# A change to a kernel

A Trainium2 kernel in Tile. Each change is traced through the code before it is run; then its result is given, and at the end why.

## The inputs

From the reference program:

~~~python
D_MODEL = 1024
BATCH = 1
SEQ = 512
DEPTH = 2
MLA_HEADS = 8
MLA_NOPE = 64
MLA_ROPE = 32
MLA_V = 64
Q_LORA = 384
KV_LORA = 256
MLA_WIDTH = MLA_HEADS * MLA_V
DIL_PAIRS = ((128, 1), (512, 4), (2048, 16))
DIL_GROUPS = 3
DIL_HEADS = 8
DIL_HD = 64
DIL_WIDTH = DIL_HEADS * DIL_HD
ROT_DIM = DIL_HD // 4
MIX_WIDTH = MLA_WIDTH + DIL_WIDTH
ROPE_THETA = 500000.0
Q_BLOCK = 128
EPS = 1e-6
IN_SPLITS = (Q_LORA, KV_LORA, MLA_ROPE, MLA_WIDTH, 3 * DIL_GROUPS * DIL_WIDTH, DIL_WIDTH)
IN_WIDTH = Q_LORA + KV_LORA + MLA_ROPE + MLA_WIDTH + 3 * DIL_GROUPS * DIL_WIDTH + DIL_WIDTH
kernel_name = "hymba_mla_dilated_window_encoder"
_drawn_inputs = setup_inputs
def setup_inputs(seed: int = 0) -> dict:
    key = jax.random.key(seed)
    ks = jax.random.split(key, 10)
    f32 = jnp.float32
    x = jax.random.normal(ks[0], (BATCH, SEQ, D_MODEL), f32)
    norm_g = 1.0 + 0.02 * jax.random.normal(ks[1], (DEPTH, D_MODEL), f32)
    w_in = jax.random.normal(ks[2], (DEPTH, D_MODEL, IN_WIDTH), f32) * D_MODEL ** -0.5
    q_norm_g = 1.0 + 0.02 * jax.random.normal(ks[3], (DEPTH, Q_LORA), f32)
    kv_norm_g = 1.0 + 0.02 * jax.random.normal(ks[4], (DEPTH, KV_LORA), f32)
    w_uq = jax.random.normal(ks[5], (DEPTH, Q_LORA, MLA_HEADS * (MLA_NOPE + MLA_ROPE)), f32) * Q_LORA ** -0.5
    w_ukv = jax.random.normal(ks[6], (DEPTH, KV_LORA, MLA_HEADS * (MLA_NOPE + MLA_V)), f32) * KV_LORA ** -0.5
    w_out = jax.random.normal(ks[7], (DEPTH, MIX_WIDTH, D_MODEL), f32) * MIX_WIDTH ** -0.5
    final_g = 1.0 + 0.02 * jax.random.normal(ks[8], (D_MODEL,), f32)
    return {"x": x, "norm_g": norm_g, "w_in": w_in, "q_norm_g": q_norm_g, "kv_norm_g": kv_norm_g,
            "w_uq": w_uq, "w_ukv": w_ukv, "w_out": w_out, "final_g": final_g}
def setup_inputs(seed=0):
    import zlib
    import numpy as np
    out = dict(_drawn_inputs(seed))
    spreads = {}
    factors = {'norm_g': 8.0, 'q_norm_g': 8.0, 'kv_norm_g': 8.0, 'final_g': 2.999}
    for name, (base, spread) in spreads.items():
        noise = np.random.default_rng([zlib.crc32(name.encode()), seed]).standard_normal(out[name].shape)
        drawn = base * np.exp(spread * noise) if base else spread * noise
        out[name] = __import__('jax').numpy.asarray(drawn.astype(out[name].dtype))
    for name, factor in factors.items():
        out[name] = (out[name] * factor).astype(out[name].dtype)
    return out
~~~

## The kernel

This version passes the check below. Parts that the changes do not touch are left out, as marked.

~~~python
from contextlib import ExitStack
import concourse.bass as bass
import concourse.tile as tile
from concourse import bass_utils, mybir
from concourse.masks import make_identity
F32 = mybir.dt.float32
FR = mybir.dt.float32r
AF = mybir.ActivationFunctionType
ALU = mybir.AluOpType
AX = mybir.AxisListType
S = 512
D = 1024
DEPTH = 2
EPS = 1e-6
BIG = -1e30
Q0, KV0, KR0, GA0, DQ0, GB0 = 0, 384, 640, 672, 1184, 5792
NG = 13
AHEAD, RATE, LAG, CAP = 4, 9.0, 3.0, 9.0
STEP = 2
LG, LP, LD, LM, LC, LN = 4.0, 1.5, 6.0, 4.5, 4.0, 5.0
SHUF = [i + 8 if i < 8 else i - 8 if i < 16 else i for i in range(32)]
def forward_order():
    dk = lambda u: [("dqk", u, 0), ("dqk", u, 1)]
    r = [("ckv", 0), ("ckv", 1), ("cq", 0), ("cq", 1), ("cq", 2), ("kr", 0)]
    r += [("v", 0, 0)] + dk(0) + [("mv", 0), ("muk", 0), ("muq", 0)] + dk(1) + [("muq", 1)]
    r += [("v", 1, 0)] + dk(2) + [("muk", 1), ("muq", 2), ("ga", 0)] + dk(3) + [("muq", 3)]
    r += [("v", 2, 0)] + dk(4) + [("ga", 1), ("mv", 1), ("muk", 2), ("muq", 4)] + dk(5) + [("muq", 5), ("gb", 0)]
    r += [("v", 0, 1), ("muk", 3), ("muq", 6), ("ga", 2)] + dk(6) + [("muq", 7), ("gb", 1)] + dk(7) + [("ga", 3)]
    r += [("v", 1, 1)] + dk(8) + dk(9) + [("v", 2, 1)] + dk(10) + dk(11) + [("gb", 2), ("gb", 3)]
    return r
def unit(u):
    return u % 6 // 2, 2 * (u // 6) + u % 2
def plan():
    t = []
    for task in ORDER:
        n = {"v": 4, "mv": 1, "muk": 1, "muq": 1}.get(task[0], 2)
        t += [task + (i,) for i in range(n)]
    for n in range(8):
        t += [("wo", n, i) for i in range(2)]
    return t
ORDER = forward_order()
PLAN = plan()
WCOLS = {"muk": 256, "muq": 384}
def F(a):
    return a.bitcast(F32)
class Weave:
    def __init__(self, rate, cap):
        self.rate, self.cap = rate, cap
        self.done, self.clock = {}, 0.0
    def ready(self, needs, lagged=True):
        return all(n in self.done and (not lagged or self.clock >= self.done[n] + lag) for n, lag in needs)
    def run(self, main, sides):
        main, sides = list(main), [list(s) for s in sides]
        cur, act, after = None, [None] * len(sides), [0.0] * len(sides)
# ... lines 55 to 102 left out
def hybrid_encoder(ctx, tc, xT, wst, gains, tables, masks, out):
    nc = tc.nc
    PSUM = bass.MemoryType.PSUM
    const = ctx.enter_context(tc.tile_pool(name="const", bufs=1))
    sb = ctx.enter_context(tc.tile_pool(name="sb", bufs=1))
    ps = ctx.enter_context(tc.tile_pool(name="ps", bufs=1, space=PSUM))
    dram = ctx.enter_context(tc.tile_pool(name="dram", bufs=1, space=bass.MemoryType.DRAM))
    uid = [0]
    def t(shape, dtype, tag, bufs):
        uid[0] += 1
        return sb.tile(shape, dtype, name=f"{tag}_{uid[0]}", tag=tag, bufs=bufs)
    def hl():
        return t([128, 2, S], FR, "hl", 15)
    def ogt():
        return t([128, S], F32, "og", 6)
    def xl():
        return t([128, S], F32, "xl", 3)
    def tmp():
        return t([128, S], F32, "tmp", 6)
    def sm(n, tag):
        return t([128, n], F32, "sm" + tag, 2)
    def psum(tag, bufs):
        uid[0] += 1
        return ps.tile([128, S], F32, name=f"{tag}_{uid[0]}", tag=tag, bufs=bufs)
    def acc():
        return psum("acc", 3)
    def sco():
        return psum("sco", 2)
    def tra():
        return psum("tra", 2)
    def pvo():
        return psum("pvo", 1)
    ident = const.tile([128, 128], F32, name="ident")
    make_identity(nc, ident)
    ones = const.tile([128, 2], F32, name="ones")
    nc.vector.memset(ones, 1.0)
    gn = const.tile([128, 2 * NG + 8], F32, name="gn")
    nc.sync.dma_start(gn, gains)
    msk = const.tile([128, 768], F32, name="msk")
    csq = const.tile([128, S], F32, name="csq")
    kbd = const.tile([128, 2, 2, S], FR, name="kbd")
    kml = [const.tile([128, 2, S], FR, name=f"kml{i}") for i in range(2)]
    x1d = dram.tile([D, S], F32, name="x1d")
    queue = [(l, i) for l in range(DEPTH) for i in range(len(PLAN))]
    ready = {}
    emitted = [0]
    def prefetch(upto):
        while emitted[0] < min(upto, len(queue)):
            l, i = queue[emitted[0]]
            c = WCOLS.get(PLAN[i][0], 512)
            raw = t([128, 512], F32, "wraw", 3)
            nc.sync.dma_start(raw[:, :c], wst[l * len(PLAN) + i, :, :c])
            w = t([128, 2, 512], FR, "whl", 5)
            nc.scalar.copy(w[:, 0, :c], raw[:, :c])
            nc.vector.tensor_tensor(w[:, 1, :c], raw[:, :c], F(w[:, 0, :c]), op=ALU.subtract)
            ready[(l,) + PLAN[i]] = w
            emitted[0] += 1
    used = [0]
    def weight(*key):
        used[0] += 1
        prefetch(used[0] + AHEAD)
        return ready.pop(key)
    def split(dst_hi, dst_lo, src):
        nc.scalar.copy(dst_hi, src)
        nc.vector.tensor_tensor(dst_lo, src, F(dst_hi), op=ALU.subtract)
    def rsqrt(y, m, n):
        z = sm(16, "z")
        nc.scalar.activation(y, m, AF.Ln)
        nc.scalar.activation(y, y, AF.Exp, scale=-0.5)
        nc.vector.tensor_tensor(z[:, :n], y, y, op=ALU.mult)
        nc.vector.tensor_tensor(z[:, :n], z[:, :n], m, op=ALU.mult)
        nc.vector.tensor_scalar(z[:, :n], z[:, :n], -0.5, 1.5, op0=ALU.mult, op1=ALU.add)
        nc.vector.tensor_tensor(y, y, z[:, :n], op=ALU.mult)
    def bcast(cols):
        b = tra()
        for i in range(4):
            nc.tensor.transpose(b[:, 128 * i:128 * i + 128], cols(i), ident)
        return b
    def triple(a, w, h, first, last):
        nc.tensor.matmul(a, w[:, 0], h[:, 0], start=first, stop=False)
        nc.tensor.matmul(a, w[:, 0], h[:, 1], start=False, stop=False)
        nc.tensor.matmul(a, w[:, 1], h[:, 0], start=False, stop=last)
    def quads(a, w, hs, k0, n):
        for k, hk in enumerate(hs, k0):
            triple(a, w[:, :, 128 * (k % 4):128 * (k % 4) + 128], hk, k == 0, k == n - 1)
        return 0.65 * len(hs)
    def sumsq_cols(sq, both):
        c = tra()
        for i in range(4):
            nc.tensor.matmul(c[:, i:i + 1], sq[:, 128 * i:128 * i + 128], ones[:, 0:1], start=True, stop=True)
        if both:
            for i in range(4):
                nc.tensor.matmul(c[:, 4 + i:5 + i], sq[:, i::4], ones[:, 0:1], start=True, stop=True)
        return c
    class Layer:
        pass
    def add_square(L, x):
        q = tmp()
        nc.scalar.activation(q, x, AF.Square)
        if L.ss is None:
            L.ss = q
        else:
            nc.gpsimd.tensor_tensor(L.ss, L.ss, q, op=ALU.add)
    def take_x(L, k, x):
        hk = hl()
        nc.scalar.mul(hk[:, 0], x, L.g(k))
        nc.vector.scalar_tensor_tensor(hk[:, 1], x, L.g(k), F(hk[:, 0]), op0=ALU.mult, op1=ALU.subtract)
        L.h.append(hk)
        add_square(L, x)
    layers = []
    for l in range(DEPTH):
        L = Layer()
        L.l, L.h, L.ss = l, [], None
        L.g = lambda j, l=l: gn[:, NG * l + j:NG * l + j + 1]
        L.raw, L.lat, L.gate, L.v, L.mv, L.q, L.og, L.st, L.p, L.mla = ({} for _ in range(10))
        L.mo, L.do = [None] * 4, [None] * 4
        layers.append(L)
    Z = Layer()
    Z.ss, Z.x = None, []
    for k in range(8):
        x = ogt() if k < 6 else xl()
        nc.sync.dma_start(x, xT[128 * k:128 * k + 128])
        take_x(layers[0], k, x)
        if k == 1:
            prefetch(2)
    nc.sync.dma_start(csq, tables[3])
    nc.sync.dma_start(msk, masks)
    nc.gpsimd.memset(F(kbd), 0.0)
    def norm(L):
        cols = sumsq_cols(L.ss, True)
        rms = t([128, 8], F32, "rms", 1)
        L.rst = t([128, 8], F32, "rst", 1)
        nc.vector.tensor_scalar(rms, cols[:, 0:8], 1.0 / D, EPS, op0=ALU.mult, op1=ALU.add)
        rsqrt(L.rst, rms, 8)
        L.r2 = t([128, 4], F32, "r2", 1)
        nc.vector.tensor_tensor(L.r2, L.rst[:, 0:4], L.rst[:, 0:4], op=ALU.mult)
        yield 0.0, LN
        L.rb = t([128, S], F32, "rb", 1)
        nc.scalar.copy(L.rb, bcast(lambda i: L.rst[:, i:i + 1].to_broadcast([128, 128])))
        L.cd, L.sd, L.csk = t([128, S], F32, "cd", 1), t([128, S], F32, "sd", 1), tmp()
        for j, tb in enumerate((L.cd, L.sd, L.csk)):
            nc.sync.dma_start(tb, tables[j])
            nc.vector.tensor_tensor(tb, tb, L.rb, op=ALU.mult)
        yield 0.4, LN
    def half_chunks(L, key):
        a = acc()
        for i in range(2):
            w = weight(L.l, *key, i)
            for j in range(0, 4, STEP):
                cost = quads(a, w, L.h[4 * i + j:4 * i + j + STEP], 4 * i + j, 8)
                if i == 0 or j + STEP < 4:
                    yield cost, 0.0
        return a
    def latent_chunk(L, name, c):
        a = yield from half_chunks(L, (name, c))
        r = ogt()
        nc.scalar.copy(r, a)
        q = tmp()
        nc.scalar.activation(q, r, AF.Square)
        if c == 0:
            L.raw[name] = [r]
            L.raw[name, "sq"] = q
        else:
            L.raw[name].append(r)
            s = L.raw[name, "sq"]
            nc.gpsimd.tensor_tensor(s, s, q, op=ALU.add)
        yield 0.65 * STEP, 0.0
    def latent(L, name, n, g0):
        c4 = sumsq_cols(L.raw.pop((name, "sq")), False)
        m = sm(4, "m")
        y = sm(4, "y")
        nc.vector.tensor_tensor(m, c4[:, 0:4], L.r2, op=ALU.mult)
        nc.vector.tensor_scalar(m, m, 1.0 / (128 * n), EPS, op0=ALU.mult, op1=ALU.add)
        rsqrt(y, m, 4)
        nc.vector.tensor_tensor(y, y, L.rst[:, 0:4], op=ALU.mult)
        yield 0.0, LN
        b = bcast(lambda i: y[:, i:i + 1].to_broadcast([128, 128]))
        L.lat[name] = []
        for c, r in enumerate(L.raw.pop(name)):
            f = tmp()
            nc.vector.scalar_tensor_tensor(f, r, L.g(g0 + c), b, op0=ALU.mult, op1=ALU.mult)
            d = hl()
            split(d[:, 0], d[:, 1], f)
            L.lat[name].append(d)
        yield 0.4, LN
    def rope_key(L):
        a = yield from half_chunks(L, ("kr", 0))
        ta, tb = tmp(), tmp()
        nc.vector.tensor_tensor(ta[64:128], a[0:64], L.csk[0:64], op=ALU.mult)
        nc.vector.tensor_tensor(tb[64:128], a[64:128], L.csk[64:128], op=ALU.mult)
        nc.vector.tensor_tensor(ta[64:128], ta[64:128], tb[64:128], op=ALU.add)
        for kt in kml:
            split(kt[64:128, 0], kt[64:128, 1], ta[64:128])
        yield 0.65 * STEP, 0.0
    def gate(L, name, p):
        a = yield from half_chunks(L, (name, p))
        z = tmp()
        nc.vector.tensor_tensor(z, a, L.rb, op=ALU.mult)
        g = t([128, S], F32, "gate", 2)
        nc.scalar.activation(g, z, AF.Tanh, scale=0.5)
        nc.vector.scalar_tensor_tensor(g, g, 1.0, z, op0=ALU.add, op1=ALU.mult)
        L.gate[name, p] = g
        yield 0.65 * STEP, 0.0
    def gated(o, g):
        f = tmp()
        nc.vector.scalar_tensor_tensor(f, o, 0.5, g, op0=ALU.mult, op1=ALU.mult)
        d = hl()
        split(d[:, 0], d[:, 1], f)
        return d
    def merge_rows(bank, o, a, where):
        r, q = slice(64 * a, 64 * a + 64), slice(64 - 64 * a, 128 - 64 * a)
        s2 = tmp()
        nc.scalar.copy(s2[r], bank[q])
        for dst, src in where:
            nc.vector.tensor_tensor(dst(o)[r], src(bank)[r], src(s2)[r], op=ALU.add)
# ... lines 318 to 321 left out
        pt = t([128, 2, S], FR, "pt", 2)
        split(pt[:, 0], pt[:, 1], b)
        return pt
    full = [(lambda o: o, lambda b: b)]
    def mla_values(L, half):
        w = weight(L.l, "mv", half, 0)
        ckv = L.lat["ckv"]
# ... lines 329 to 362 left out
    def mla_scores(L, hd, hq):
# ... lines 364 to 366 left out
        o, lc, nm = L.mla[p]
        q, kt = L.q["m", hd], kml[a]
        for qb in (2 * hq, 2 * hq + 1):
            s = sco()
            triple(s, q[:, :, 128 * qb:128 * qb + 128], kt, True, True)
            nc.vector.tensor_reduce(nm[:, qb, a:a + 1], s, axis=AX.X, op=ALU.max, negate=True)
            pt = t([128, S], F32, "p", 8)
            nc.scalar.activation(pt, s, AF.Exp, bias=nm[:, qb, a:a + 1], scale=1.0, accum_out=lc[:, qb, a:a + 1])
            L.p["m", hd, qb] = pt
        yield 1.3, 1.0
    def mla_head(L, hd):
        p, a = hd // 2, hd % 2
        o, lc, nm = L.mla[p]
# ... lines 380 to 394 left out
            if hq == 1:
                merge_rows(pv, o, a, full)
            yield 0.9, LP
        if a == 1:
            nc.vector.reciprocal(lc, lc)
    def expand(cols):
        ex = tmp()
        nc.scalar.copy(ex.rearrange("p (b a d) -> p b a d", b=4, a=2), cols.unsqueeze(3).to_broadcast([128, 4, 2, 64]))
        return ex
    def mla_out(L, p):
        o, lc, nm = L.mla.pop(p)
        ex = expand(lc)
        yield 0.0, LC
        b = bcast(lambda i: ex[:, 128 * i:128 * i + 128])
        nc.vector.tensor_tensor(o, o, b, op=ALU.mult)
        L.mo[p] = gated(o, L.gate.pop(("ga", p)))
        yield 0.4, 2.0
    def dil_values(L, g, half):
        banks = [acc(), acc()]
        for i in range(4):
# ... lines 415 to 437 left out
    def rope(L, a, order):
        t1, u = tmp(), tmp()
        nc.vector.stream_shuffle(u, a, SHUF)
        nc.vector.tensor_tensor(t1, a, L.cd, op=ALU.mult)
        nc.gpsimd.tensor_tensor(u, u, L.sd, op=ALU.mult)
        if order == "nat":
            nc.vector.tensor_tensor(t1, t1, u, op=ALU.add)
            return t1
        f = tmp()
        if order == "res":
            v = lambda x: x.rearrange("p (t r) -> p t r", r=4)
            nc.vector.tensor_tensor(f.rearrange("p (r t) -> p t r", r=4), v(t1), v(u), op=ALU.add)
        else:
            v = lambda x: x.rearrange("p (b c) -> p b c", c=64)
            nc.vector.tensor_tensor(v(f)[:, 0:2], v(t1)[:, 0:8:7], v(u)[:, 0:8:7], op=ALU.add)
            nc.vector.tensor_tensor(v(f)[:, 2:8], v(t1)[:, 1:7], v(u)[:, 1:7], op=ALU.add)
        return f
    def dil_qk(L, u, qk):
        g, p = unit(u)
        a = yield from half_chunks(L, ("dqk", u, qk))
        if qk == 0:
            f = rope(L, a, "res" if g else "rot")
            q = t([128, 2, S], FR, "q", 3)
            split(q[:, 0], q[:, 1], f)
            L.q["d", u] = q
        else:
            f = rope(L, a, "res" if g else "nat")
            for i in range(2):
                r = slice(64 * i, 64 * i + 64)
                split(kbd[r, 0, i], kbd[r, 1, i], f[r])
        yield 0.65 * STEP, 0.0
    def chunked(x):
        return x.rearrange("p (b c) -> p b c", c=64)
    unrotate = [(lambda o: chunked(o)[:, 0:8:7], lambda b: chunked(b)[:, 0:2]),
                (lambda o: chunked(o)[:, 1:7], lambda b: chunked(b)[:, 2:8])]
    def near_scores(L, u, part):
        g, p = unit(u)
        q = L.q["d", u]
        if part == 0:
            L.st[p, 0] = t([128, 4, 4], F32, "st0", 3)
        st = L.st[p, 0]
        for i in (2 * part, 2 * part + 1):
            s = sco()
            c = slice(128 * i, 128 * i + 128)
            if i:
                ks = [kbd[:, lo, :, 128 * (i - 1):128 * (i + 1)] for lo in range(2)]
                so = s.rearrange("p (a x) -> p a x", a=2)
            else:
                ks = [kbd[:, lo].rearrange("p a (c x) -> p a c x", c=4)[:, :, 0:4:3] for lo in range(2)]
                so = s.rearrange("p (a c x) -> p a c x", a=2, c=2)
            nc.tensor.matmul(so, q[:, 0, c], ks[0], start=True, stop=False)
            nc.tensor.matmul(so, q[:, 0, c], ks[1], start=False, stop=False)
            nc.tensor.matmul(so, q[:, 1, c], ks[0], start=False, stop=True)
            m = msk[:, 0:256] if i else msk[:, 256:512]
            pt = t([128, S], F32, "p", 8)
            for a in range(2):
# ... lines 494 to 498 left out
                nc.scalar.activation(pa, pa, AF.Exp, bias=st[:, i, a:a + 1], scale=-1.0,
                                     accum_out=st[:, i, 2 + a:3 + a])
            L.p["d", u, i] = pt
        yield 1.3, 1.0
    def near_out(L, u):
        g, p = unit(u)
        v = L.v[g, p]
# ... lines 506 to 525 left out
        L.og[p, g] = o
    def far_scores(L, u, part):
        g, p = unit(u)
        q = L.q["d", u]
        if g == 1 and part == 0:
            L.st[p, 1] = t([128, 4, 8], F32, "st1", 3)
        st, off = L.st[p, 1], 4 * (g - 1)
        m = msk[:, 512 + 128 * (g - 1):640 + 128 * (g - 1)]
        for rp in (part,):
            s = sco()
            pt = t([128, S], F32, "p", 8)
# ... lines 537 to 580 left out
                    nc.vector.tensor_copy(dst, src)
            yield 0.65, LP
        L.og[p, g] = o
    def combine(L, p):
        rws = []
        for which, w in ((0, 4), (1, 8)):
            st = L.st.pop((p, which))
            rows = tra()
            for i in range(4):
                nc.tensor.transpose(rows[0:w, 128 * i:128 * i + 128], st[:, i], ident)
            rw = tmp()[0:w]
            if which == 0:
                for dst, src in unrotate:
                    nc.scalar.copy(dst(rw), src(rows[0:w]))
            else:
                nc.scalar.copy(rw.rearrange("p (t r) -> p r t", r=4), rows[0:w].rearrange("p (r t) -> p r t", r=4))
            rws.append((rw, w))
        yield 0.9, LC
        nat = tra()
        n3 = nat[:, 0:48].rearrange("p (b x) -> p b x", b=4)
        for which, (rw, w) in enumerate(rws):
            for i in range(4):
                nc.tensor.transpose(n3[:, i, 4 * which:4 * which + w], rw[:, 128 * i:128 * i + 128], ident[0:w, 0:w])
        ns = t([128, 48], F32, "ns", 1)
        nc.vector.tensor_copy(ns, nat[:, 0:48])
        n4 = ns.rearrange("p (b g k a) -> p b k g a", b=4, g=3, k=2)
        ngm, ngl = n4[:, :, 0], n4[:, :, 1]
        mm = t([128, 4, 2], F32, "mm", 1)
        nc.vector.tensor_reduce(mm, ngm.rearrange("p b g a -> p b a g"), axis=AX.X, op=ALU.min)
        e = t([128, 4, 3, 2], F32, "e", 1)
        nc.vector.tensor_tensor(e, mm.unsqueeze(2).to_broadcast([128, 4, 3, 2]), ngm, op=ALU.subtract)
        nc.scalar.activation(e, e, AF.Exp)
        el = t([128, 4, 3, 2], F32, "el", 1)
        nc.vector.tensor_tensor(el, e, ngl, op=ALU.mult)
        ls = t([128, 4, 2], F32, "ls", 1)
        nc.vector.tensor_reduce(ls, el.rearrange("p b g a -> p b a g"), axis=AX.X, op=ALU.add)
        nc.vector.reciprocal(ls, ls)
        nc.vector.tensor_tensor(e, e, ls.unsqueeze(2).to_broadcast([128, 4, 3, 2]), op=ALU.mult)
        exs = [expand(e[:, :, gg]) for gg in range(3)]
        yield 0.5, 2 * LC
        os = [L.og.pop((p, gg)) for gg in range(3)]
        for gg in range(3):
            b = bcast(lambda i: exs[gg][:, 128 * i:128 * i + 128])
            nc.vector.tensor_tensor(os[gg], os[gg], b, op=ALU.mult)
            if gg < 2:
                yield 0.45, 0.5
        nc.gpsimd.tensor_tensor(os[0], os[0], os[1], op=ALU.add)
        nc.vector.tensor_tensor(os[0], os[0], os[2], op=ALU.add)
        L.do[p] = gated(os[0], L.gate.pop(("gb", p)))
        yield 0.45, 0.5
    def out_part(L, n, part):
        ms = L.mo + L.do
        if part == 0:
            L.wo[n] = (acc(), [weight(L.l, "wo", n, i) for i in range(2)])
            a, w = L.wo[n]
            quads(a, w[0], ms[0:4], 0, 8)
            quads(a, w[1], ms[4:6], 4, 8)
            yield 3.9, 0.0
            return
        a, w = L.wo.pop(n)
        quads(a, w[1], ms[6:8], 6, 8)
        last = L.l + 1 == DEPTH
        x = xl()
        nc.sync.dma_start(x, (xT if L.l == 0 else x1d)[128 * n:128 * n + 128])
        y = ogt() if last and n < 6 else x
        nc.vector.tensor_tensor(y, x, a, op=ALU.add)
        if last:
            add_square(Z, y)
            Z.x.append(y)
        else:
            nc.sync.dma_start(x1d[128 * n:128 * n + 128], y)
            take_x(layers[L.l + 1], n, y)
        yield 1.3, 0.0
    main, nline, sline, tline, cline = ([] for _ in range(5))
    for L in layers:
        l = L.l
        L.wo = {}
        k = lambda *a: (l,) + a
        now = lambda *labels: [(x, 0.0) for x in labels]
        later = lambda *labels: [(x, LAG) for x in labels]
        task = lambda line, label, needs, f, *a: line.append((label, needs, lambda f=f, L=L, a=a: f(L, *a)))
        task(nline, k("norm"), later(k("ckv", 0)), norm)
        task(nline, k("lckv"), later(k("ckv", 1), k("norm")), latent, "ckv", 2, 11)
        task(nline, k("lcq"), later(k("cq", 2), k("norm")), latent, "cq", 3, 8)
        for o in ORDER:
            kind, a = o[0], o[1:]
            if kind in ("ckv", "cq"):
                task(main, k(*o), [], latent_chunk, kind, a[0])
            elif kind == "kr":
                task(main, k(*o), now(k("norm")), rope_key)
            elif kind in ("ga", "gb"):
# ... lines 672 to 683 left out
        at = {o: i for i, o in enumerate(ORDER)}
        att = []
# ... lines 686 to 690 left out
        for u in range(12):
            g, p = unit(u)
            i = at["dqk", u, 1]
            att.append((i, ("d", u), [k("dqk", u, 0), k("dqk", u, 1), k("v", g, p // 2)],
                        far_scores if g else near_scores, far_out if g else near_out))
            if g == 2:
                att.append((max(i, at["gb", p]) + 0.5, ("do", p), [k("gb", p)], None, combine))
        before = [[], []]
        parts = {("mo", p): [k("o", "m", 2 * p + 1)] for p in range(4)}
        parts.update({("do", p): [k("o", "d", 6 * (p // 2) + 2 * g + p % 2) for g in range(3)] for p in range(4)})
        for _, (what, n), needs, scores, f in sorted(att, key=lambda x: x[0]):
            if scores:
                task(sline, k("s0", what, n), [(x, LD if what == "d" else LM) for x in needs], scores, n, 0)
                task(sline, k("s", what, n), now(*before[0]), scores, n, 1)
                task(tline, k("o", what, n), [(k("s", what, n), LG)], f, n)
                before = [before[1], [("t", l, what, n)]]
            else:
                task(cline, k(what, n), later(*needs, *parts[what, n]), f, n)
        early = [k("mo", p) for p in range(4)] + [k("do", 0), k("do", 1)]
        late = early + [k("do", 2), k("do", 3)]
        for n in range(3):
            task(main, k("wp", n), now(*early), out_part, n, 0)
        for n in range(8):
            if n >= 3:
                task(main, k("wp", n), now(*late), out_part, n, 0)
            task(main, k("wo", n), now(*late), out_part, n, 1)
    Weave(RATE, CAP).run(main, [nline, sline, tline, cline])
    cols = sumsq_cols(Z.ss, False)
    rms = t([128, 4], F32, "fm", 1)
    rst = t([128, 4], F32, "fr", 1)
    nc.vector.tensor_scalar(rms, cols[:, 0:4], 1.0 / D, EPS, op0=ALU.mult, op1=ALU.add)
    rsqrt(rst, rms, 4)
    b = bcast(lambda i: rst[:, i:i + 1].to_broadcast([128, 128]))
    for k in range(8):
        nc.vector.scalar_tensor_tensor(Z.x[k], Z.x[k], gn[:, 2 * NG + k:2 * NG + k + 1], b,
                                       op0=ALU.mult, op1=ALU.mult)
        nc.sync.dma_start(out[128 * k:128 * k + 128], Z.x[k])
def weight_tiles(w_in, w_uq, w_ukv, w_out):
    import numpy as np
    def kmajor(w, k0, kn, cols):
        return w[128 * k0:128 * (k0 + kn)][:, cols].reshape(kn, 128, len(cols)).transpose(1, 0, 2).reshape(128, -1)
    r = np.arange
    swap = np.concatenate([r(16, 32), r(16)])
    tiles = []
    for l in range(DEPTH):
        for key in PLAN:
            kind = key[0]
            if kind in ("ckv", "cq", "kr", "ga", "gb", "dqk"):
                i = key[-1]
                if kind == "kr":
                    cols = KR0 + np.concatenate([swap, swap, r(32), r(32)])
                elif kind == "dqk":
                    g, p = unit(key[1])
                    cols = DQ0 + 1536 * g + 512 * key[2] + 128 * p + r(128)
                else:
# ... lines 746 to 763 left out
    return np.ascontiguousarray(np.stack([pad(m) for m in tiles]))
def constants():
    import numpy as np
    def rope(dim):
        e = np.arange(0, dim, 2, dtype=np.float32) / np.float32(dim)
        inv = np.float32(1.0) / np.power(500000.0, e.astype(np.float64)).astype(np.float32)
        ang = (np.arange(S, dtype=np.float32)[None, :] * inv[:, None]).astype(np.float64)
        return np.cos(ang).astype(np.float32), np.sin(ang).astype(np.float32)
    cm, sm = rope(32)
    cdd, sdd = rope(16)
    one, zero = np.ones((48, S), np.float32), np.zeros((48, S), np.float32)
    cd = np.concatenate([cdd, cdd, one] * 2)
    sd = np.concatenate([-sdd, sdd, zero] * 2)
    c32, s32 = np.concatenate([cm, cm]), np.concatenate([-sm, sm])
    csk = np.concatenate([s32, s32, c32, c32])
    csq = np.concatenate([np.ones((64, S), np.float32), c32, s32]) * np.float32(96 ** -0.5)
    tables = np.stack([cd, sd, csk, csq]).astype(np.float32)
    p, x = np.arange(128)[:, None], np.arange(256)[None, :]
    y = x[:, :128]
    ok = [(x - p >= 0) & (x - p <= 128),
          np.abs(np.where(p < 64, p, 384 + p) - np.where(x < 128, x, 256 + x)) <= 64,
          np.abs(p - y) <= 64, p % 4 == y % 4]
    masks = np.where(np.concatenate(ok, axis=1), 0.0, BIG).astype(np.float32)
    return tables, masks
def kernel(**inputs):
# ... lines 789 to 791 left out
    cols = lambda g: g.reshape(-1, 128).T
# ... lines 793 to 803 left out
    args = [nc.dram_tensor(n, v.shape, mybir.dt.from_np(v.dtype), kind="ExternalInput").ap() for n, v in arrays.items()]
    args.append(nc.dram_tensor("out_0_dram", (D, S), F32, kind="ExternalOutput").ap())
# ... lines 806 to 810 left out
~~~

## The check

Each version is built for the chip and then run in the instruction-level simulator with its race detector on. The run must end, and the outputs must be finite and agree with the reference within bounds. A version can fail by a data race, a semaphore race, a deadlock, NaN or inf, wrong values, a read of memory that it has not written, or a refusal by the build. The simulator fills memory that was never written with NaN and refuses most reads of bytes that still belong to an earlier tile. Tile gives a tile its slot at its first write; tiles of one tag take their slots in the order in which the code first writes them, while other ready work may be reordered; a deadlock over slots is found when the kernel is built.

## Change 1, to the kernel above

~~~diff
--- before.py
+++ after.py
@@ -21,7 +21,7 @@
 SHUF = [i + 8 if i < 8 else i - 8 if i < 16 else i for i in range(32)]
 def forward_order():
     dk = lambda u: [("dqk", u, 0), ("dqk", u, 1)]
-    r = [("ckv", 0), ("ckv", 1), ("cq", 0), ("cq", 1), ("cq", 2), ("kr", 0)]
+    r = [("ckv",), ("cq", 0), ("cq", 1), ("cq", 2), ("kr",)]
     r += [("v", 0, 0)] + dk(0) + [("mv", 0), ("muk", 0), ("muq", 0)] + dk(1) + [("muq", 1)]
     r += [("v", 1, 0)] + dk(2) + [("muk", 1), ("muq", 2), ("ga", 0)] + dk(3) + [("muq", 3)]
     r += [("v", 2, 0)] + dk(4) + [("ga", 1), ("mv", 1), ("muk", 2), ("muq", 4)] + dk(5) + [("muq", 5), ("gb", 0)]
@@ -33,11 +33,12 @@
 def plan():
     t = []
     for task in ORDER:
-        n = {"v": 4, "mv": 1, "muk": 1, "muq": 1}.get(task[0], 2)
-        t += [task + (i,) for i in range(n)]
+        n = {"v": 4, "mv": 1, "muk": 1, "muq": 1, "kr": 1}.get(task[0], 2)
+        t += [("ckv", c, i) for i in range(2) for c in range(2)] if task[0] == "ckv" else [task + (i,) for i in range(n)]
     for n in range(8):
         t += [("wo", n, i) for i in range(2)]
     return t
+TOGETHER = ((0, 1), (2,), (3,))
 ORDER = forward_order()
 PLAN = plan()
 WCOLS = {"muk": 256, "muq": 384}
@@ -138,7 +139,7 @@
     nc.vector.memset(ones, 1.0)
     gn = const.tile([128, 2 * NG + 8], F32, name="gn")
     nc.sync.dma_start(gn, gains)
-    msk = const.tile([128, 768], F32, name="msk")
+    msk = const.tile([128, 640], F32, name="msk")
     csq = const.tile([128, S], F32, name="csq")
     kbd = const.tile([128, 2, 2, S], FR, name="kbd")
     kml = [const.tile([128, 2, S], FR, name=f"kml{i}") for i in range(2)]
@@ -152,11 +153,19 @@
             c = WCOLS.get(PLAN[i][0], 512)
             raw = t([128, 512], F32, "wraw", 3)
             nc.sync.dma_start(raw[:, :c], wst[l * len(PLAN) + i, :, :c])
-            w = t([128, 2, 512], FR, "whl", 5)
-            nc.scalar.copy(w[:, 0, :c], raw[:, :c])
-            nc.vector.tensor_tensor(w[:, 1, :c], raw[:, :c], F(w[:, 0, :c]), op=ALU.subtract)
+            w = wtile(l, PLAN[i])
+            hi, lo, src = w[:, 0, :c], w[:, 1, :c], raw[:, :c]
+            if PLAN[i][0] == "kr":
+                v = w.rearrange("p l n -> p (l n)").rearrange("p (k l n) -> p k l n", l=2, n=64)
+                hi, lo, src = v[:, :, 0], v[:, :, 1], src.rearrange("p (k n) -> p k n", n=64)
+            nc.scalar.copy(hi, src)
+            nc.vector.tensor_tensor(lo, src, F(hi), op=ALU.subtract)
             ready[(l,) + PLAN[i]] = w
             emitted[0] += 1
+    def wtile(l, key):
+        if l + 1 == DEPTH and key[0] == "wo" and key[1] > 5:
+            return hl()
+        return t([128, 2, 512], FR, "whl", 5)
     used = [0]
     def weight(*key):
         used[0] += 1
@@ -208,7 +217,6 @@
         nc.scalar.mul(hk[:, 0], x, L.g(k))
         nc.vector.scalar_tensor_tensor(hk[:, 1], x, L.g(k), F(hk[:, 0]), op0=ALU.mult, op1=ALU.subtract)
         L.h.append(hk)
-        add_square(L, x)
     layers = []
     for l in range(DEPTH):
         L = Layer()
@@ -218,13 +226,18 @@
         L.mo, L.do = [None] * 4, [None] * 4
         layers.append(L)
     Z = Layer()
-    Z.ss, Z.x = None, []
+    Z.ss = None
+    nc.scalar.activation(ones[:, 1:2], ones[:, 0:1], AF.Exp)
+    xs = []
     for k in range(8):
         x = ogt() if k < 6 else xl()
         nc.sync.dma_start(x, xT[128 * k:128 * k + 128])
+        xs.append(x)
         take_x(layers[0], k, x)
-        if k == 1:
-            prefetch(2)
+        if k in (0, 4):
+            prefetch(emitted[0] + 2)
+    for x in xs:
+        add_square(layers[0], x)
     nc.sync.dma_start(csq, tables[3])
     nc.sync.dma_start(msk, masks)
     nc.gpsimd.memset(F(kbd), 0.0)
@@ -253,8 +266,7 @@
                 if i == 0 or j + STEP < 4:
                     yield cost, 0.0
         return a
-    def latent_chunk(L, name, c):
-        a = yield from half_chunks(L, (name, c))
+    def keep_latent(L, name, c, a):
         r = ogt()
         nc.scalar.copy(r, a)
         q = tmp()
@@ -266,7 +278,22 @@
             L.raw[name].append(r)
             s = L.raw[name, "sq"]
             nc.gpsimd.tensor_tensor(s, s, q, op=ALU.add)
+    def latent_chunk(L, name, c):
+        a = yield from half_chunks(L, (name, c))
+        keep_latent(L, name, c, a)
         yield 0.65 * STEP, 0.0
+    def latent_pair(L):
+        a = [acc(), acc()]
+        for i in range(2):
+            w = [weight(L.l, "ckv", c, i) for c in range(2)]
+            for k in range(4 * i, 4 * i + 4):
+                for c in range(2):
+                    quads(a[c], w[c], L.h[k:k + 1], k, 8)
+                if k < 7:
+                    yield 1.3, 0.0
+        for c in range(2):
+            keep_latent(L, "ckv", c, a[c])
+        yield 1.3, 0.0
     def latent(L, name, n, g0):
         c4 = sumsq_cols(L.raw.pop((name, "sq")), False)
         m = sm(4, "m")
@@ -286,14 +313,24 @@
             L.lat[name].append(d)
         yield 0.4, LN
     def rope_key(L):
-        a = yield from half_chunks(L, ("kr", 0))
-        ta, tb = tmp(), tmp()
+        a = acc()
+        w = weight(L.l, "kr", 0).rearrange("p l n -> p (l n)")
+        for k in range(8):
+            for lo in range(2):
+                nc.tensor.matmul(a, w[:, 128 * k:128 * k + 128], L.h[k][:, lo], start=k == 0 and lo == 0,
+                                 stop=k == 7 and lo == 1)
+            if k == 3:
+                yield 1.7, 0.0
+        ta, tb, tc_ = tmp(), tmp(), tmp()
         nc.vector.tensor_tensor(ta[64:128], a[0:64], L.csk[0:64], op=ALU.mult)
         nc.vector.tensor_tensor(tb[64:128], a[64:128], L.csk[64:128], op=ALU.mult)
         nc.vector.tensor_tensor(ta[64:128], ta[64:128], tb[64:128], op=ALU.add)
+        nc.scalar.copy(tb[64:96], ta[96:128])
+        nc.scalar.copy(tb[96:128], ta[64:96])
+        nc.vector.tensor_tensor(tc_[64:128], ta[64:128], tb[64:128], op=ALU.add)
         for kt in kml:
-            split(kt[64:128, 0], kt[64:128, 1], ta[64:128])
-        yield 0.65 * STEP, 0.0
+            split(kt[64:128, 0], kt[64:128, 1], tc_[64:128])
+        yield 1.7, 0.0
     def gate(L, name, p):
         a = yield from half_chunks(L, (name, p))
         z = tmp()
@@ -371,7 +408,10 @@
             triple(s, q[:, :, 128 * qb:128 * qb + 128], kt, True, True)
             nc.vector.tensor_reduce(nm[:, qb, a:a + 1], s, axis=AX.X, op=ALU.max, negate=True)
             pt = t([128, S], F32, "p", 8)
-            nc.scalar.activation(pt, s, AF.Exp, bias=nm[:, qb, a:a + 1], scale=1.0, accum_out=lc[:, qb, a:a + 1])
+            l1 = lc[:, qb, a:a + 1]
+            nc.scalar.activation(pt, s, AF.Exp, bias=nm[:, qb, a:a + 1], scale=1.0, accum_out=l1)
+            nc.vector.reciprocal(l1, l1)
+            nc.gpsimd.tensor_scalar(pt, pt, l1, 0.0, op0=ALU.mult, op1=ALU.add)
             L.p["m", hd, qb] = pt
         yield 1.3, 1.0
     def mla_head(L, hd):
@@ -395,20 +435,13 @@
             if hq == 1:
                 merge_rows(pv, o, a, full)
             yield 0.9, LP
-        if a == 1:
-            nc.vector.reciprocal(lc, lc)
     def expand(cols):
         ex = tmp()
         nc.scalar.copy(ex.rearrange("p (b a d) -> p b a d", b=4, a=2), cols.unsqueeze(3).to_broadcast([128, 4, 2, 64]))
         return ex
     def mla_out(L, p):
-        o, lc, nm = L.mla.pop(p)
-        ex = expand(lc)
-        yield 0.0, LC
-        b = bcast(lambda i: ex[:, 128 * i:128 * i + 128])
-        nc.vector.tensor_tensor(o, o, b, op=ALU.mult)
-        L.mo[p] = gated(o, L.gate.pop(("ga", p)))
-        yield 0.4, 2.0
+        L.mo[p] = gated(L.mla.pop(p)[0], L.gate.pop(("ga", p)))
+        yield 0.0, 0.0
     def dil_values(L, g, half):
         banks = [acc(), acc()]
         for i in range(4):
@@ -458,36 +491,52 @@
         if qk == 0:
             f = rope(L, a, "res" if g else "rot")
             q = t([128, 2, S], FR, "q", 3)
-            split(q[:, 0], q[:, 1], f)
+            if g:
+                split(q[:, 0], q[:, 1], f)
+            else:
+                for i in range(2):
+                    hi, lo = slice(64 * i, 64 * i + 64), slice(64 - 64 * i, 128 - 64 * i)
+                    nc.scalar.copy(q[hi, i], f[hi])
+                    nc.vector.tensor_tensor(q[lo, i], f[hi], F(q[hi, i]), op=ALU.subtract)
             L.q["d", u] = q
         else:
             f = rope(L, a, "res" if g else "nat")
+            if g == 1 and p % 2 == 0:
+                nc.gpsimd.memset(F(kbd[64:128, :, 0]), 0.0)
+                nc.gpsimd.memset(F(kbd[0:64, :, 1]), 0.0)
             for i in range(2):
                 r = slice(64 * i, 64 * i + 64)
                 split(kbd[r, 0, i], kbd[r, 1, i], f[r])
+                if g == 0:
+                    nc.gpsimd.tensor_scalar(kbd[64 - 64 * i:128 - 64 * i, :, i], F(kbd[r, :, i]), 1.0, 0.0,
+                                            op0=ALU.mult, op1=ALU.add)
         yield 0.65 * STEP, 0.0
     def chunked(x):
         return x.rearrange("p (b c) -> p b c", c=64)
     unrotate = [(lambda o: chunked(o)[:, 0:8:7], lambda b: chunked(b)[:, 0:2]),
                 (lambda o: chunked(o)[:, 1:7], lambda b: chunked(b)[:, 2:8])]
+    def stat(L, p, which):
+        ps = next(x for x in TOGETHER if p in x)
+        if (ps, which) not in L.st:
+            L.st[ps, which] = t([128, 4, 4 * (1 + which) * len(ps)], F32, f"st{which}{len(ps)}", 2)
+        w = 4 * (1 + which)
+        return L.st[ps, which][:, :, w * (p - ps[0]):w * (p - ps[0]) + w]
     def near_scores(L, u, part):
         g, p = unit(u)
         q = L.q["d", u]
-        if part == 0:
-            L.st[p, 0] = t([128, 4, 4], F32, "st0", 3)
-        st = L.st[p, 0]
+        st = stat(L, p, 0)
         for i in (2 * part, 2 * part + 1):
             s = sco()
             c = slice(128 * i, 128 * i + 128)
-            if i:
-                ks = [kbd[:, lo, :, 128 * (i - 1):128 * (i + 1)] for lo in range(2)]
-                so = s.rearrange("p (a x) -> p a x", a=2)
-            else:
-                ks = [kbd[:, lo].rearrange("p a (c x) -> p a c x", c=4)[:, :, 0:4:3] for lo in range(2)]
-                so = s.rearrange("p (a c x) -> p a c x", a=2, c=2)
-            nc.tensor.matmul(so, q[:, 0, c], ks[0], start=True, stop=False)
-            nc.tensor.matmul(so, q[:, 0, c], ks[1], start=False, stop=False)
-            nc.tensor.matmul(so, q[:, 1, c], ks[0], start=False, stop=True)
+            for a in range(2):
+                so = s[:, 256 * a:256 * a + 256]
+                if i:
+                    ks = [kbd[:, lo, a, 128 * (i - 1):128 * (i + 1)] for lo in range(2)]
+                else:
+                    ks = [kbd[:, lo, a].rearrange("p (c x) -> p c x", c=4)[:, 0:4:3] for lo in range(2)]
+                    so = so.rearrange("p (c x) -> p c x", c=2)
+                nc.tensor.matmul(so, q[:, a, c], ks[0], start=True, stop=False)
+                nc.tensor.matmul(so, q[:, a, c], ks[1], start=False, stop=True)
             m = msk[:, 0:256] if i else msk[:, 256:512]
             pt = t([128, S], F32, "p", 8)
             for a in range(2):
@@ -499,7 +548,7 @@
                 nc.scalar.activation(pa, pa, AF.Exp, bias=st[:, i, a:a + 1], scale=-1.0,
                                      accum_out=st[:, i, 2 + a:3 + a])
             L.p["d", u, i] = pt
-        yield 1.3, 1.0
+        yield 0.9, 1.0
     def near_out(L, u):
         g, p = unit(u)
         v = L.v[g, p]
@@ -527,10 +576,8 @@
     def far_scores(L, u, part):
         g, p = unit(u)
         q = L.q["d", u]
-        if g == 1 and part == 0:
-            L.st[p, 1] = t([128, 4, 8], F32, "st1", 3)
-        st, off = L.st[p, 1], 4 * (g - 1)
-        m = msk[:, 512 + 128 * (g - 1):640 + 128 * (g - 1)]
+        st, off = stat(L, p, 1), 4 * (g - 1)
+        m = msk[:, 64:192] if g == 1 else msk[:, 512:640]
         for rp in (part,):
             s = sco()
             pt = t([128, S], F32, "p", 8)
@@ -581,10 +628,11 @@
                     nc.vector.tensor_copy(dst, src)
             yield 0.65, LP
         L.og[p, g] = o
-    def combine(L, p):
+    def combine(L, ps):
+        n = len(ps)
         rws = []
-        for which, w in ((0, 4), (1, 8)):
-            st = L.st.pop((p, which))
+        for which, w in ((0, 4 * n), (1, 8 * n)):
+            st = L.st.pop((ps, which))
             rows = tra()
             for i in range(4):
                 nc.tensor.transpose(rows[0:w, 128 * i:128 * i + 128], st[:, i], ident)
@@ -597,37 +645,58 @@
             rws.append((rw, w))
         yield 0.9, LC
         nat = tra()
-        n3 = nat[:, 0:48].rearrange("p (b x) -> p b x", b=4)
+        n3 = nat[:, 0:48 * n].rearrange("p (b n x) -> p b n x", b=4, n=n)
         for which, (rw, w) in enumerate(rws):
             for i in range(4):
-                nc.tensor.transpose(n3[:, i, 4 * which:4 * which + w], rw[:, 128 * i:128 * i + 128], ident[0:w, 0:w])
-        ns = t([128, 48], F32, "ns", 1)
-        nc.vector.tensor_copy(ns, nat[:, 0:48])
-        n4 = ns.rearrange("p (b g k a) -> p b k g a", b=4, g=3, k=2)
+                nc.tensor.transpose(n3[:, i, :, 4 * which:4 + 8 * which], rw[:, 128 * i:128 * i + 128], ident[0:w, 0:w])
+        ns = t([128, 96], F32, "ns", 1)[:, 0:48 * n]
+        nc.vector.tensor_copy(ns, nat[:, 0:48 * n])
+        n4 = ns.rearrange("p (b g k a) -> p b k g a", g=3, k=2, a=2)
         ngm, ngl = n4[:, :, 0], n4[:, :, 1]
-        mm = t([128, 4, 2], F32, "mm", 1)
+        full = [128, 4 * n, 3, 2]
+        mm = t([128, 8, 2], F32, "mm", 1)[:, 0:4 * n]
         nc.vector.tensor_reduce(mm, ngm.rearrange("p b g a -> p b a g"), axis=AX.X, op=ALU.min)
-        e = t([128, 4, 3, 2], F32, "e", 1)
-        nc.vector.tensor_tensor(e, mm.unsqueeze(2).to_broadcast([128, 4, 3, 2]), ngm, op=ALU.subtract)
+        e = t([128, 8, 3, 2], F32, "e", 1)[:, 0:4 * n]
+        nc.vector.tensor_tensor(e, mm.unsqueeze(2).to_broadcast(full), ngm, op=ALU.subtract)
         nc.scalar.activation(e, e, AF.Exp)
-        el = t([128, 4, 3, 2], F32, "el", 1)
+        el = t([128, 8, 3, 2], F32, "el", 1)[:, 0:4 * n]
         nc.vector.tensor_tensor(el, e, ngl, op=ALU.mult)
-        ls = t([128, 4, 2], F32, "ls", 1)
+        ls = t([128, 8, 2], F32, "ls", 1)[:, 0:4 * n]
         nc.vector.tensor_reduce(ls, el.rearrange("p b g a -> p b a g"), axis=AX.X, op=ALU.add)
         nc.vector.reciprocal(ls, ls)
-        nc.vector.tensor_tensor(e, e, ls.unsqueeze(2).to_broadcast([128, 4, 3, 2]), op=ALU.mult)
-        exs = [expand(e[:, :, gg]) for gg in range(3)]
-        yield 0.5, 2 * LC
-        os = [L.og.pop((p, gg)) for gg in range(3)]
-        for gg in range(3):
-            b = bcast(lambda i: exs[gg][:, 128 * i:128 * i + 128])
-            nc.vector.tensor_tensor(os[gg], os[gg], b, op=ALU.mult)
-            if gg < 2:
-                yield 0.45, 0.5
-        nc.gpsimd.tensor_tensor(os[0], os[0], os[1], op=ALU.add)
-        nc.vector.tensor_tensor(os[0], os[0], os[2], op=ALU.add)
-        L.do[p] = gated(os[0], L.gate.pop(("gb", p)))
-        yield 0.45, 0.5
+        nc.vector.tensor_tensor(e, e, ls.unsqueeze(2).to_broadcast(full), op=ALU.mult)
+        e5 = e.rearrange("p (b n) g a -> p b n g a", n=n)
+        for j, p in enumerate(ps):
+            exs = [expand(e5[:, :, j, gg]) for gg in range(3)]
+            yield 0.25, (1 if j else 2) * LC
+            os = [L.og.pop((p, gg)) for gg in range(3)]
+            for gg in range(3):
+                b = bcast(lambda i: exs[gg][:, 128 * i:128 * i + 128])
+                nc.vector.tensor_tensor(os[gg], os[gg], b, op=ALU.mult)
+                if gg < 2:
+                    yield 0.45, 0.5
+            nc.gpsimd.tensor_tensor(os[0], os[0], os[1], op=ALU.add)
+            nc.vector.tensor_tensor(os[0], os[0], os[2], op=ALU.add)
+            L.do[p] = gated(os[0], L.gate.pop(("gb", p)))
+            yield 0.45, 0.5
+    def out_add(L, n, a, c, last):
+        if n not in L.x:
+            x = xl()
+            nc.sync.dma_start(x, (xT if L.l == 0 else x1d)[128 * n:128 * n + 128])
+            L.x[n] = (x, ogt() if last and n < 6 else x)
+        x, y = L.x[n]
+        nc.vector.tensor_tensor(y[:, c], x[:, c], a, op=ALU.add)
+        if last:
+            q = tmp()
+            nc.scalar.activation(q[:, c], y[:, c], AF.Square)
+            if n == 0:
+                Z.ss = q
+            else:
+                nc.gpsimd.tensor_tensor(Z.ss[:, c], Z.ss[:, c], q[:, c], op=ALU.add)
+            return
+        nc.sync.dma_start(x1d[128 * n:128 * n + 128], y)
+        take_x(layers[L.l + 1], n, y)
+        add_square(layers[L.l + 1], y)
     def out_part(L, n, part):
         ms = L.mo + L.do
         if part == 0:
@@ -639,33 +708,53 @@
             return
         a, w = L.wo.pop(n)
         quads(a, w[1], ms[6:8], 6, 8)
-        last = L.l + 1 == DEPTH
-        x = xl()
-        nc.sync.dma_start(x, (xT if L.l == 0 else x1d)[128 * n:128 * n + 128])
-        y = ogt() if last and n < 6 else x
-        nc.vector.tensor_tensor(y, x, a, op=ALU.add)
-        if last:
-            add_square(Z, y)
-            Z.x.append(y)
-        else:
-            nc.sync.dma_start(x1d[128 * n:128 * n + 128], y)
-            take_x(layers[L.l + 1], n, y)
+        out_add(L, n, a, slice(0, S), L.l + 1 == DEPTH)
         yield 1.3, 0.0
+    def out_half(L, n, half):
+        ms = L.mo + L.do
+        if half == 0:
+            L.wo[n] = [weight(L.l, "wo", n, i) for i in range(2)]
+        w = L.wo[n]
+        c = slice(256 * half, 256 * half + 256)
+        a = acc()[:, 0:256]
+        for k in range(8):
+            triple(a, w[k // 4][:, :, 128 * (k % 4):128 * (k % 4) + 128], ms[k][:, :, c], k == 0, k == 7)
+        out_add(L, n, a, c, True)
+        yield 2.6, 0.0
+    def final(L, half):
+        c = slice(256 * half, 256 * half + 256)
+        cols = tra()
+        for i in range(2):
+            j = 2 * half + i
+            nc.tensor.matmul(cols[:, i:i + 1], Z.ss[:, 128 * j:128 * j + 128], ones[:, 0:1], start=True, stop=True)
+        rms, rst = sm(2, "fm"), sm(2, "fr")
+        nc.vector.tensor_scalar(rms, cols[:, 0:2], 1.0 / D, EPS, op0=ALU.mult, op1=ALU.add)
+        rsqrt(rst, rms, 2)
+        yield 0.4, 3.0
+        b = tra()
+        for i in range(2):
+            nc.tensor.transpose(b[:, 128 * i:128 * i + 128], rst[:, i:i + 1].to_broadcast([128, 128]), ident)
+        for n in range(8):
+            y = L.x[n][1]
+            nc.vector.scalar_tensor_tensor(y[:, c], y[:, c], gn[:, 2 * NG + n:2 * NG + n + 1], b[:, 0:256],
+                                           op0=ALU.mult, op1=ALU.mult)
+            nc.sync.dma_start(out[128 * n:128 * n + 128, c], y[:, c])
+        yield 0.2, 0.0
     main, nline, sline, tline, cline = ([] for _ in range(5))
     for L in layers:
         l = L.l
-        L.wo = {}
+        L.wo, L.x = {}, {}
         k = lambda *a: (l,) + a
         now = lambda *labels: [(x, 0.0) for x in labels]
         later = lambda *labels: [(x, LAG) for x in labels]
         task = lambda line, label, needs, f, *a: line.append((label, needs, lambda f=f, L=L, a=a: f(L, *a)))
-        task(nline, k("norm"), later(k("ckv", 0)), norm)
-        task(nline, k("lckv"), later(k("ckv", 1), k("norm")), latent, "ckv", 2, 11)
+        task(nline, k("norm"), later(k("ckv")), norm)
+        task(nline, k("lckv"), later(k("ckv"), k("norm")), latent, "ckv", 2, 11)
         task(nline, k("lcq"), later(k("cq", 2), k("norm")), latent, "cq", 3, 8)
         for o in ORDER:
             kind, a = o[0], o[1:]
             if kind in ("ckv", "cq"):
-                task(main, k(*o), [], latent_chunk, kind, a[0])
+                task(main, k(*o), [], *((latent_chunk, "cq", a[0]) if a else (latent_pair,)))
             elif kind == "kr":
                 task(main, k(*o), now(k("norm")), rope_key)
             elif kind in ("ga", "gb"):
@@ -693,11 +782,13 @@
             i = at["dqk", u, 1]
             att.append((i, ("d", u), [k("dqk", u, 0), k("dqk", u, 1), k("v", g, p // 2)],
                         far_scores if g else near_scores, far_out if g else near_out))
-            if g == 2:
-                att.append((max(i, at["gb", p]) + 0.5, ("do", p), [k("gb", p)], None, combine))
+        for tg in TOGETHER:
+            last = [u for u in range(12) if unit(u) == (2, tg[-1])][0]
+            i = max([at["dqk", last, 1]] + [at["gb", p] for p in tg])
+            att.append((i + 0.5, ("do", tg), [k("gb", p) for p in tg], None, combine))
         before = [[], []]
         parts = {("mo", p): [k("o", "m", 2 * p + 1)] for p in range(4)}
-        parts.update({("do", p): [k("o", "d", 6 * (p // 2) + 2 * g + p % 2) for g in range(3)] for p in range(4)})
+        parts.update({("do", tg): [k("o", "d", u) for u in range(12) if unit(u)[1] in tg] for tg in TOGETHER})
         for _, (what, n), needs, scores, f in sorted(att, key=lambda x: x[0]):
             if scores:
                 task(sline, k("s0", what, n), [(x, LD if what == "d" else LM) for x in needs], scores, n, 0)
@@ -706,25 +797,22 @@
                 before = [before[1], [("t", l, what, n)]]
             else:
                 task(cline, k(what, n), later(*needs, *parts[what, n]), f, n)
-        early = [k("mo", p) for p in range(4)] + [k("do", 0), k("do", 1)]
-        late = early + [k("do", 2), k("do", 3)]
+        early = [k("mo", p) for p in range(4)] + [k("do", tg) for tg in TOGETHER[:1]]
+        late = early + [k("do", tg) for tg in TOGETHER[1:]]
         for n in range(3):
             task(main, k("wp", n), now(*early), out_part, n, 0)
-        for n in range(8):
-            if n >= 3:
-                task(main, k("wp", n), now(*late), out_part, n, 0)
+        for n in range(3):
             task(main, k("wo", n), now(*late), out_part, n, 1)
+        if l + 1 < DEPTH:
+            for n in range(3, 8):
+                task(main, k("wp", n), [], out_part, n, 0)
+                task(main, k("wo", n), [], out_part, n, 1)
+        else:
+            for half in range(2):
+                for n in range(3, 8):
+                    task(main, k("wh", n, half), [], out_half, n, half)
+                task(cline, k("fin", half), later(k("wh", 7, half)), final, half)
     Weave(RATE, CAP).run(main, [nline, sline, tline, cline])
-    cols = sumsq_cols(Z.ss, False)
-    rms = t([128, 4], F32, "fm", 1)
-    rst = t([128, 4], F32, "fr", 1)
-    nc.vector.tensor_scalar(rms, cols[:, 0:4], 1.0 / D, EPS, op0=ALU.mult, op1=ALU.add)
-    rsqrt(rst, rms, 4)
-    b = bcast(lambda i: rst[:, i:i + 1].to_broadcast([128, 128]))
-    for k in range(8):
-        nc.vector.scalar_tensor_tensor(Z.x[k], Z.x[k], gn[:, 2 * NG + k:2 * NG + k + 1], b,
-                                       op0=ALU.mult, op1=ALU.mult)
-        nc.sync.dma_start(out[128 * k:128 * k + 128], Z.x[k])
 def weight_tiles(w_in, w_uq, w_ukv, w_out):
     import numpy as np
     def kmajor(w, k0, kn, cols):
@@ -735,11 +823,11 @@
     for l in range(DEPTH):
         for key in PLAN:
             kind = key[0]
-            if kind in ("ckv", "cq", "kr", "ga", "gb", "dqk"):
+            if kind == "kr":
+                tiles.append(kmajor(w_in[l], 0, 8, KR0 + np.concatenate([r(32), swap])))
+            elif kind in ("ckv", "cq", "ga", "gb", "dqk"):
                 i = key[-1]
-                if kind == "kr":
-                    cols = KR0 + np.concatenate([swap, swap, r(32), r(32)])
-                elif kind == "dqk":
+                if kind == "dqk":
                     g, p = unit(key[1])
                     cols = DQ0 + 1536 * g + 512 * key[2] + 128 * p + r(128)
                 else:
@@ -775,14 +863,14 @@
     cd = np.concatenate([cdd, cdd, one] * 2)
     sd = np.concatenate([-sdd, sdd, zero] * 2)
     c32, s32 = np.concatenate([cm, cm]), np.concatenate([-sm, sm])
-    csk = np.concatenate([s32, s32, c32, c32])
+    csk = np.concatenate([c32, s32, c32, s32])
     csq = np.concatenate([np.ones((64, S), np.float32), c32, s32]) * np.float32(96 ** -0.5)
     tables = np.stack([cd, sd, csk, csq]).astype(np.float32)
     p, x = np.arange(128)[:, None], np.arange(256)[None, :]
     y = x[:, :128]
     ok = [(x - p >= 0) & (x - p <= 128),
           np.abs(np.where(p < 64, p, 384 + p) - np.where(x < 128, x, 256 + x)) <= 64,
-          np.abs(p - y) <= 64, p % 4 == y % 4]
+          p % 4 == y % 4]
     masks = np.where(np.concatenate(ok, axis=1), 0.0, BIG).astype(np.float32)
     return tables, masks
 def kernel(**inputs):
~~~

### Trace

1. Hunks in order.
- `forward_order`/`plan`: ckv becomes one paired task; kr becomes one weight tile; `TOGETHER` is added.
- `msk` shrinks from 768 to 640 columns.
- `prefetch`/`wtile`: kr gets an interleaved hi/lo layout; last-layer `wo` tiles with n > 5 move from tag `whl` (5) to `hl` (15).
- `take_x`/input load: squares are taken after the loop; `xs` keeps the x tiles.
- `latent_pair`: two `acc` banks, two weights held.
- `rope_key`: 16 matmuls, a fold by ScalarE copies, a third `tmp`.
- `mla_scores`, `mla_out`: probabilities are normalised early; the later broadcast is gone.
- `dil_qk`, `near_scores`: group 0 packs q hi/lo on opposite partition halves, and `kbd` holds k on both.
- `stat`, `combine`: statistics for pair (0, 1) are shared.
- `out_add`, `out_half`, `final`: the last layer's n = 3..7 run in two column halves; `L.x`, `L.wo`, `acc`, `xl`, `og`, `tmp` are touched.
- Task lists, `weight_tiles`, `csk` and masks follow.

2. ckv order. `plan` emits ("ckv",0,0), ("ckv",1,0), ("ckv",0,1), ("ckv",1,1). `latent_pair` asks `weight(L.l, "ckv", c, i)` with i outer and c inner, which is the same order. After the second call used = 2 and emitted = 6, so tile 6 of `whl` waits for tile 1. Tile 1 is released after the k = 0..3 matmuls, which need only h tiles and tile 1 itself. No cycle arises there. `norm` needs `k("ckv")` and the main label is `k(*("ckv",))`, the same tuple.

3. kr. `kmajor(w_in[l], 0, 8, ...)` gives 8 × 64 = 512 columns. The rearranged `w` has k = 8, l = 2, n = 64, so all 1024 columns are written before `w[:, 128*k:128*k+128]` reads them. Output rows 0..63 are the hi part and 64..127 the lo part. With `csk` = c, s, c, s, `ta[64:96]` holds k·c and `ta[96:128]` holds swap·s. The two copies swap these halves into `tb`, and `tc_` has the rotated key in both. That equals the earlier duplicated rows, with every row of 64..127 written.

4. Group 0 scores. `q[hi, i]` is hi on the head's own half and `q[lo, i]` is the residue on the other half. `kbd[64 - 64*i:128 - 64*i, :, i]` duplicates k, so both matmuls form the complete hi/lo product. Is the block diagonal restored for groups 1 and 2? `unit(2)` = (1, 0) and `unit(8)` = (1, 2); both hit `g == 1 and p % 2 == 0`, so the two memsets zero the off-diagonal parts before later units write only the diagonal.

5. Statistics. For ps = (0, 1), w is 8 and 16. `n3[:, i, :, 0:4]` covers 2 × 4 = 8 columns and `n3[:, i, :, 4:12]` covers 16, matching the transposes. For one-element groups 4 and 8 match. `nat` is written in full for 48·n columns. Mask slice `msk[:, 64:192]` gives y = x − 64, so 0 ≤ y + 64 − p ≤ 128, which is |p − y| ≤ 64; it agrees with the removed mask. `msk[:, 512:640]` is the residue mask.

6. Early normalisation. `reciprocal(l1, l1)` follows the accumulated sum, and the GpSimd multiply scales `pt`, all in SBUF. GpSimd touches no PSUM here. The consumer `mla_head` is partly left out; its printed tail only merges rows.

7. Last-layer weights. Number the `wo` tiles 2n + i, 0..15. `wtile` sends `key[1] > 5` to `hl`, that is 12..15. Tiles 0..11 stay in `whl`. `hl` at that time: 8 outputs in `ms` plus 4, so 12 of 15; that tag is sufficient.

8. `whl` in the half loop. Tasks run (3,0), (4,0), (5,0), (6,0), (7,0), (3,1), and so on. `L.wo[n]` is fetched at half 0 and read again at half 1 through `w = L.wo[n]`. So tiles 6, 7 (n = 3), 8, 9 (n = 4) and 10, 11 (n = 5) each have their last reader in half 1. Tiles 0..5 are done after `("wo", 2)`. Six tiles are then live together over five slots. Tiles 6..10 take the slots; tile 11 waits for one of them, and the earliest release is after the matmuls of (3,1).

9. Could reordering save it? The matmuls of (5,0) for k = 4..7 need tile 11, but (3,1) does not depend on them, so the scheduler might put (3,1) first. That requires `acc`, three slots, first written in code order: a(3,0), a(4,0), a(5,0), a(6,0), a(7,0), a(3,1). a(5,0) starts with tile 10 and stays held without tile 11. So a(3,1) gets a slot only if a(6,0) or a(7,0) is released.

10. a(6,0) is released by `nc.vector.tensor_tensor(y[:, c], x[:, c], a, op=ALU.add)`, which needs `x = xl()` for n = 6. `xl` has three slots. For n = 3, 4, 5 `L.x[n]` keeps x, and half 1 reads `x[:, c]` again, so three slots are held until (3,1), (4,1), (5,1). x for n = 6 cannot be written before (3,1) has added, and x for n = 7 comes after it.

11. The cycle closes. a(5,0) waits for tile 11, which waits for (3,1). a(6,0) and a(7,0) wait for `xl` slots, which wait for (3,1). These three occupy or precede the whole of `acc`, and a(3,1) waits for one of them. No other reader frees a slot: `ogt` holds y, not x, and `final` half 0 needs (7,0). The left-out lines do not use `xl` or the last `wo` tiles in the printed tasks.

12. Other half-loop accesses: `Z.ss = q` at n = 0 is written over all 512 columns by `slice(0, S)`, and later half-column adds read columns written by their own activation. Nothing there is unwritten. PSUM stays at 3 + 2 + 2 + 1 = 8 banks.

13. Weighing. The arithmetic rewrites hold where printed. The slot cycle over `whl`, `xl` and `acc` in layer 1 does not depend on timing, since first writes of each tag keep code order. The forecast is a deadlock over slots, found at the build. The remaining doubt is an operand rule on a new instruction refusing the kernel earlier.

Verdict before the run: it deadlocks (chance of passing: 5 in 100).

### Result

The version deadlocked.

~~~text
DeadlockException: Deadlock detected!
Tile whl_1858_10295 (needed by I-10296, InstTensorCopy from kernel.py::161) is waiting for a slot of tag 'whl' of pool 'sb' (bufs=5); all of that tag's slots are held by whl_1803_10055, whl_1805_10060, whl_1819_10122, whl_1821_10127, whl_1856_10290.
Tile xl_1880_10439 (needed by I-10440, InstDMACopy from kernel.py::685) is waiting for a slot of tag 'xl' of pool 'sb' (bufs=3); all of that tag's slots are held by xl_1860_10323, xl_1868_10365, xl_1876_10407.
Tile acc_1885_10476 (needed by I-10477, InstMatmult from kernel.py::191) is waiting for a slot of tag 'acc' of pool 'ps' (bufs=3); all of that tag's slots are held by acc_1875_10382, acc_1879_10414, acc_1882_10445.
If the tiles on a line above must be live at the same time, raise bufs= for their tag or give some of them another tag.
  line 894, in kernel: with tile.TileContext(nc) as tc, ExitStack() as ctx:
~~~

## Trying a fix

Steps 8 to 11 found it: whl_1858 is tile 11, xl_1880 is x for n = 6, acc_1885 is a(3,1). The repair must supply room in both SBUF tags: tiles 10, 11 move to `hl`, and x for n < 6 loads straight into its `og` tile.

~~~diff
--- before.py
+++ after.py
@@ -164,5 +164,5 @@
             emitted[0] += 1
     def wtile(l, key):
-        if l + 1 == DEPTH and key[0] == "wo" and key[1] > 5:
+        if l + 1 == DEPTH and key[0] == "wo" and key[1] > 4:
             return hl()
         return t([128, 2, 512], FR, "whl", 5)
@@ -682,7 +682,7 @@
     def out_add(L, n, a, c, last):
         if n not in L.x:
-            x = xl()
+            x = ogt() if last and n < 6 else xl()
             nc.sync.dma_start(x, (xT if L.l == 0 else x1d)[128 * n:128 * n + 128])
-            L.x[n] = (x, ogt() if last and n < 6 else x)
+            L.x[n] = (x, x)
         x, y = L.x[n]
         nc.vector.tensor_tensor(y[:, c], x[:, c], a, op=ALU.add)
~~~

In the half loop `whl` now holds tiles 6 to 9, four of 5; `hl` holds eight outputs and six weights, 14 of 15; `xl` holds two of 3 and `og` six of 6. So a(6,0) and a(7,0) can be released before a(3,1). The add becomes in place on the same columns, and no space is added. The remaining risk is a second fault, in values or a race, that the build stop hid; the printed arithmetic holds, so passing is likelier. Chance of passing: 80 in 100.

The patched version passed the check.

The run confirms that the build orders every slot and that the simulated values and races pass; the patched version was not run on a chip. It cures the fault. "The repair must supply room in both SBUF tags" is false by the code: with tile 11 in `hl`, a(5,0) is released and a(3,1) can take its bank. x for n < 6 now waits for an `og` slot.

## Why change 1 failed

The deciding rule is the settled one that tiles of one tag are first written in code order, so a(3,1) cannot pass a(6,0) and a(7,0) on the way to a bank. Before the change an n open between its two parts held its bank and `w[1]`, for at most three n at a time, and no x, which is loaded in part 1. Part 1 went on in that same bank, so it never waited for another `acc` slot.

On a chip. The build stops while the instructions are being ordered, so no program exists and nothing reaches a chip.

The trace in hindsight. The forecast was right. Steps 8 to 11 decided it and hold, and the message names the holders that they derive. Step 11's remark that left-out lines do not use these tiles was a guess, and step 6 stopped at the left-out part of `mla_head`. The doubt about an operand rule is settled for the build and simulator: the patched version keeps those instructions and passed the check. The trace named no second fault, and none showed.

To carry over. When a loop is split into two passes that reuse tiles held from the first, count for every tag the tiles that stay live until the second pass, then follow, in code order, whether each later first write of either pass can get its slot while those tiles are held.
